# A change to a kernel

A Trainium2 kernel in raw Bass. Each change is traced through the code before it is run; then its result is given, and at the end why.

## The inputs

From the reference program:

~~~python
D_MODEL = 1024
BATCH = 1
SEQ = 256
DEPTH = 2
GRID_W = 64
CTX_LEN = 256
N_HEADS = D_MODEL // 128
HEAD_DIM = 64
V_DIM = 2 * HEAD_DIM
QK_WIDTH = N_HEADS * 2 * HEAD_DIM
V_WIDTH = N_HEADS * V_DIM
F_GROUPS = 4
F_WIDTH = D_MODEL // 2
F_GROUP_DIM = F_WIDTH // F_GROUPS
IN_WIDTH = 2 * QK_WIDTH + V_WIDTH + F_WIDTH
Q_BLOCK = 128
ROPE_THETA = 10000.0
ROPE_AXIS_DIM = HEAD_DIM // 2
ROPE_HALF = ROPE_AXIS_DIM // 2
ATTN_SCALE = HEAD_DIM ** -0.5
N_EXPERTS = 16
N_GROUPS = 4
EXPERTS_PER_GROUP = N_EXPERTS // N_GROUPS
TOP_K = 2
D_EXPERT = D_MODEL // 2
EPS = 1e-6
kernel_name = "hybrid_diffattn_fourier_groupmoe_dit"
_drawn_inputs = setup_inputs
def setup_inputs(seed: int = 0) -> dict:
    key = jax.random.key(seed)
    ks = jax.random.split(key, 24)
    f32 = jnp.float32
    L, D = DEPTH, D_MODEL
    nrm = lambda k, shape, s: jax.random.normal(k, shape, f32) * s
    return {
        "x": nrm(ks[0], (BATCH, SEQ, D), 1.0),
        "c": nrm(ks[1], (BATCH, D), 1.0),
        "ctx": nrm(ks[2], (BATCH, CTX_LEN, D), 1.0),
        "c_ctx": nrm(ks[3], (D,), 1.0),
        "w_ada": nrm(ks[4], (L, D, 6 * D), 0.5 * D ** -0.5),
        "b_ada": nrm(ks[5], (L, 6 * D), 0.02),
        "g_norm1": 1.0 + nrm(ks[6], (L, D), 0.02),
        "w_in": nrm(ks[7], (L, D, IN_WIDTH), D ** -0.5),
        "lam_qk": nrm(ks[8], (L, 4, HEAD_DIM), 0.1),
        "g_subln": 1.0 + nrm(ks[9], (L, V_DIM), 0.02),
        "w_attn_out": nrm(ks[10], (L, V_WIDTH, D), V_WIDTH ** -0.5),
        "w_four_out": nrm(ks[11], (L, F_WIDTH, D), F_WIDTH ** -0.5),
        "w_gate": nrm(ks[12], (L, D, 2 * D), D ** -0.5),
        "b_gate": nrm(ks[13], (L, 2 * D), 0.02),
        "w_out": nrm(ks[14], (L, D, D), D ** -0.5),
        "g_norm2": 1.0 + nrm(ks[15], (L, D), 0.02),
        "w_router": nrm(ks[16], (D, N_EXPERTS), D ** -0.5),
        "b_router": nrm(ks[17], (N_EXPERTS,), 0.01),
        "w_e_gate": nrm(ks[18], (L, N_EXPERTS, D, D_EXPERT), D ** -0.5),
        "w_e_up": nrm(ks[19], (L, N_EXPERTS, D, D_EXPERT), D ** -0.5),
        "w_e_down": nrm(ks[20], (L, N_EXPERTS, D_EXPERT, D), D_EXPERT ** -0.5),
        "g_final": 1.0 + nrm(ks[21], (D,), 0.02),
    }
def setup_inputs(seed=0):
    import zlib
    import numpy as np
    out = dict(_drawn_inputs(seed))
    spreads = {}
    factors = {'g_norm1': 4.028, 'lam_qk': 3.019, 'g_subln': 3.098, 'b_gate': 4.179, 'g_final': 2.75}
    for name, (base, spread) in spreads.items():
        noise = np.random.default_rng([zlib.crc32(name.encode()), seed]).standard_normal(out[name].shape)
        drawn = base * np.exp(spread * noise) if base else spread * noise
        out[name] = __import__('jax').numpy.asarray(drawn.astype(out[name].dtype))
    for name, factor in factors.items():
        out[name] = (out[name] * factor).astype(out[name].dtype)
    return out
~~~

## The kernel

This version passes the check below. Parts that the changes do not touch are left out, as marked.

~~~python
import math
from contextlib import ExitStack
import numpy as np
import concourse.bass as bass
from concourse import mybir
F32 = mybir.dt.float32
F32R = mybir.dt.float32r
I32 = mybir.dt.int32
U32 = mybir.dt.uint32
ACT = mybir.ActivationFunctionType
ALU = mybir.AluOpType
AX = mybir.AxisListType
P = 128
D = 1024
KT = D // P
T = 512
SEQ = 256
DEPTH = 2
# ... lines 19 to 22 left out
NE = 16
# ... lines 24 to 26 left out
ATT_SCALE = HD ** -0.5
BIG = 3.0e38
CK = 2
CW = 512
RAW = 8
SPL = 4
AG = 6 * D // CW
# ... lines 34 to 38 left out
AF = 12
WS = 4
BANKS = 7
# ... lines 42 to 49 stand in the diff
V_BADA, V_G1, V_G2, V_BG, V_SUB, V_GF, V_C = 0, 48, 56, 64, 80, 81, 89
V_ROWS = 105
C_ID, C_ONE, C_TRI = 0, 128, 256
C_RC, C_RS = 384, 640
C_CD = 896
C_CL, C_SL = 1152, 1664
# ... lines 56 to 59 left out
C_COLS = 2335
def constants():
    t = np.zeros((P, C_COLS), np.float64)
# ... lines 63 to 104 left out
def build(nc, x, c, ctx_tok, c_ctx, w_ada, b_ada, g_norm1, w_in, lam_qk, g_subln, w_attn_out,
          w_four_out, w_gate, b_gate, w_out, g_norm2, w_router, b_router, w_e_gate, w_e_up,
          w_e_down, g_final, consts, out):
# ... lines 108 to 110 left out
    def place(nbytes):
        o = at[0]
        at[0] += -(-nbytes // 32) * 32
        assert at[0] <= nc.sbuf_usable_end, (at[0], nc.sbuf_usable_end)
        return o
    def view(name, shape, dt, offset):
        return nc.alloc_sbuf_tensor_at(name, shape, dt, offset=offset)
    KB = 1024
    o_raw, o_hi, o_lo = place(RAW * 4 * KB), place(SPL * 4 * KB), place(SPL * 4 * KB)
# ... lines 120 to 126 stand in the diff
    A = view("att_a", [P, 2, T], F32, rX + 8 * KB)
    AT = view("att_at", [P, 2, T], F32, rX + 12 * KB)
    Hhi = view("h_hi", [P, KT, T], F32R, rH)
    Hlo = view("h_lo", [P, KT, T], F32R, rH + 16 * KB)
    O = view("o_tok", [P, 4, HEADS, P], F32, rH)
    whi8 = view("w_hi_more", [P, SPL, CK, CW], F32R, rH)
    wlo8 = view("w_lo_more", [P, SPL, CK, CW], F32R, rH + 16 * KB)
    h2T = view("h2_feat", [P, KT, T], F32, rH)
    h2tok = view("h2_tok", [P, 4, D], F32, rH + 16 * KB)
    QK = view("qk", [P, 2 * HEADS, T], F32, rQ)
    Zhi = view("z_hi", [P, FG, T], F32R, rQ)
    Zlo = view("z_lo", [P, FG, T], F32R, rQ + 8 * KB)
    OThi = view("ot_hi", [P, KT, T], F32R, rQ)
# ... lines 140 to 156 left out
    zrow = view("zrow", [P, D], F32, rQ + 28 * KB)
    ring16 = view("ring16", [P, 16, CK, CW], F32, o_raw)
    ring_h = view("ring_h", [P, 8, CK, CW], F32, rH)
    ring_g = view("ring_g", [P, 8, CK, CW], F32, rG)
    h2rows = view("h2_rows", [P, 2, D], F32, rQ)
    xT1 = view("xT1", [P, 2, KT, P], F32, rQ + 8 * KB)
    sg1 = view("sg1", [P, 2, DE // 2], F32, rQ + 16 * KB)
    he1 = view("he1", [P, 2, DE // 2], F32, rQ + 18 * KB)
    heT1 = view("heT1", [P, 2, 2, P], F32, rQ + 20 * KB)
    ytile1 = view("ytile1", [P, 2, CW], F32, rQ + 22 * KB)
    pick = view("pick", [P, 4, NE, P], F32R, rG)
    pick1 = view("pick1", [P, 4, NE, HC], F32, rG)
    outt = view("outt", [P, 2, D], F32, rG)
# ... lines 170 to 177 stand in the diff
    ot32 = view("ot32", [P, 2, T], F32, rV)
    sg = view("sg", [P, DE], F32, rV)
    gu = view("gu", [P, DE], F32, rV + 2 * KB)
# ... lines 181 to 187 left out
    tok0 = view("tok0", [P, 4, D], F32, rG)
    y1 = view("y1", [P, 4, D], F32, rG)
    token_major = view("token_major", [P, 4, D], F32, rV)
    ada_room = view("ada_room", [P, AF - AB, CK, CW], F32, rH)
    tsq = view("tok_sq", [P, D], F32, rG + 16 * KB)
    zsq = view("z_sq", [P, 2, D], F32, rQ + 8 * KB)
# ... lines 194 to 201 left out
    def small(name, shape, dt=F32):
        return view(name, shape, dt, place(int(np.prod(shape[1:])) * 4))
# ... lines 204 to 215 left out
    rstd = small("rstd", [P, 4])
    brb = small("brb", [P, NE])
    epst = small("epst", [P, 1])
    warmed = small("warmed", [P, 2])
    lamv = view("lamv", [P, 4 * DEPTH, HD], F32, rV + 2 * KB)
    lprod = view("lprod", [P, 2 * DEPTH, HD], F32, rV + 4 * KB)
    lsum = small("lsum", [P, 2 * DEPTH])
    lexp = small("lexp", [P, 2 * DEPTH])
    nlam = small("nlam", [P, DEPTH])
    gsub = small("gsub", [P, 1])
    amax = small("amax", [P, 2, 2])
    aneg = small("aneg", [P, 2, 2])
# ... lines 228 to 234 stand in the diff
    r_at = [rV]
    def passing(name, shape, dt=F32):
        o = r_at[0]
# ... lines 238 to 247 left out
    ta = passing("ta", [P, 4, NE])
# ... lines 249 to 271 left out
    ps = es.enter_context(nc.psum_tensor("ps", [P, 8, 512], F32))
# ... lines 273 to 281 left out
    def per_layer(*names):
        return [[sem(f"{name}_{i}") for i in range(DEPTH)] for name in names]
# ... lines 284 to 311 left out
    e_out = [[sem(f"e_out_{i}_{j}") for j in range(2)] for i in range(DEPTH)]
# ... lines 313 to 315 left out
    r_in = r_new[:FIRST_RAW] + raw_in + r_new[FIRST_RAW:]
    r_used, l_t, l_c = sem("r_used"), sem("l_t"), sem("l_c")
    e_xt, e_xh, e_xl, e_sig, e_he, e_ht, e_hh, e_hl, e_ya, e_yd = (
        sem(f"e_{k}") for k in ("xt", "xh", "xl", "sig", "he", "ht", "hh", "hl", "ya", "yd"))
    u_t, u_xa, u_xb, u_sg, u_he, u_ht, u_hc, u_y = e_xt, e_xh, e_xl, e_sig, e_he, e_ht, e_hl, e_ya
    f_go, f_in, f_dn, f_out, f_pe, f_act, f_dve = per_layer("f_go", "f_in", "f_dn", "f_out", "f_pe", "f_act", "f_dve")
    y_in = [sem(f"y_in{t}") for t in range(4)]
    y_sum = [sem(f"y_sum_{i}") for i in range(DEPTH)]
    z_first, z_put, z_sum, z_ss, z_std, out_ready, out_done = (
# ... lines 325 to 334 left out
    def chunk_of(i, s, ch):
        kind = s[0]
# ... lines 337 to 350 left out
    r_place = {c_: n_ for n_, c_ in enumerate(r_stream)}
    r_done = lambda kind, e: r_place[(kind, e, 3)] + 1
    def r_base(n):
        k = n % RING - FIRST_RAW
        return raw_value(exp0[1] - RAW + k, None, 0) if 0 <= k < RAW else 0
    def r_slot(n):
        k = n % RING
        if k < 6:
            return ring_g[:, k if k < 2 else k + 2, :, :]
        if k < 22:
            return ring16[:, k - FIRST_RAW, :, :]
        return ring_h[:, k - 18 if k < 26 else k - 26, :, :]
# ... lines 363 to 447 left out
        before = exp0[0] // WS if slot(n) < WS else 0
        v = 16 * (before + (n - exp0[0]) // RAW + 1)
        return v if it is None else v + it * (16 * (per // RAW))
    def load(sp, n, src, it=None, per=0):
# ... lines 452 to 458 left out
        for ch in range(4):
# ... lines 460 to 477 left out
    def split_hi(act, n, it=None, per=0):
# ... lines 479 to 481 left out
        act.activation(whi(n), raw[:, slot(n), :, :], ACT.Copy).then_inc(hi_ready, 1)
# ... lines 483 to 489 left out
    def last_bank(t):
        return ps[:, 5:7, :] if t == 0 else ps[:, 3:8:4, :]
# ... lines 492 to 495 left out
    def spread(ap, shape):
        return ap.to_broadcast(shape)
    def load_vectors(eng, i):
        rows = [(V_C, c[0], 8), (V_C + 8, c_ctx, 8), (V_BADA, b_ada[i], 48), (V_G1, g_norm1[i], 8),
                (V_G2, g_norm2[i], 8), (V_BG, b_gate[i], 16), (V_SUB, g_subln[i], 1), (V_GF, g_final, 8)]
        for r, src, k in rows:
            eng.dma_start((vrow, vrow1)[i][r:r + k, :], src.rearrange("(k p) -> k p", p=P)).then_inc(vec_in[i], 16)
    block = es.enter_context(nc.Block())
    @block.sync
    def _(sp):
        sp.dma_start(cst[:, 0:C_TRI], consts[:, 0:C_TRI]).then_inc(cst_in, 16)
        for s_, src in enumerate((ctx_tok, x)):
            sp.dma_start(tok0[:, 2 * s_:2 * s_ + 2, :], src[0].rearrange("(t p) n -> p t n", p=P)).then_inc(tok_in, 16)
        first4 = stream_of(0)[:WS]
        for n, (s, ch) in enumerate(first4):
            load(sp, n, chunk_of(0, s, ch))
        sp.dma_start(cst[:, C_TRI:], consts[:, C_TRI:]).then_inc(cst2_in, 16)
        for i in range(DEPTH):
# ... lines 514 to 518 left out
            def weights(n, w, e, it=None):
                for ch in range(4):
                    if w is w_e_down:
                        src = w[i, e, ch * P:(ch + 1) * P, :].rearrange("p (h n) -> p h n", h=2)
                    else:
                        src = w[i, e, CK * ch * P:CK * (ch + 1) * P, :].rearrange("(p k) n -> p k n", k=CK)
                    load(sp, n + ch, src, it, 24)
            if i == 0:
# ... lines 527 to 534 left out
                for e in (NE - 2, NE - 1):
                    weights(nb + EXP_CHUNKS * NE - 4 * (NE - e), w_e_down, e)
            else:
                for n, (kind, e, ch) in enumerate(r_stream):
                    if n == 0:
                        sp.wait_ge(m_l, KT * i + KT)
                    elif FIRST_RAW <= n < FIRST_RAW + RAW:
                        sp.wait_ge(lo_ready, nb - RAW + n - FIRST_RAW + 1)
                    elif n == FIRST_RAW + RAW:
                        sp.wait_ge(w_used, nb)
                    elif n == RING - 4:
# ... lines 546 to 552 stand in the diff
                            "(p k) n -> p k n", k=CK)
                    sp.dma_start(r_slot(n), src).then_inc(r_in[n % RING], 16)
            sp.wait_ge(rt_loc, i + 1)
            over = sp.value_load(most[0:1, 0:1], min_val=0, max_val=T)
            nt = len(tiles[i])
            with sp.If(over > CAP[i]):
                if i == 0:
                    sp.wait_ge(lo_ready, exp0[i] + NE * EXP_CHUNKS)
                else:
                    sp.wait_ge(r_used, len(r_stream))
                with sp.Fori(0, NE) as e:
                    first = sp.value_load(starts[0:1, bass.ds(e, 1)], min_val=0, max_val=2 * T)
                    for r in range(nt):
# ... lines 566 to 572 left out
                        sp.dma_start(raw[:, 0:4, :, :].rearrange("p s k n -> p (s k n)").rearrange("p (k n) -> p k n", n=D),
                                     w_e_down[i, e].rearrange("(k p) n -> p k n", p=P)).then_inc(f_dn[i], 16)
# ... lines 575 to 578 left out
        for t in range(2):
            sp.wait_ge(out_ready, t + 1)
            sp.dma_start(out[0, t * P:(t + 1) * P, :], outt[:, t, :]).then_inc(out_done, 16)
        sp.wait_ge(out_done, 32)
    @block.gpsimd
    def _(pool):
        pool.memset(cond[:, :, :], 0.0).then_inc(filled, 1)
        pool.memset(epst[:, :], EPS).then_inc(filled, 1)
        pool.memset(zrow[:, :], 0.0).then_inc(filled, 1)
        for b in range(5):
            load_ada(pool, b)
            if b == AF // AB - 1:
                load_vectors(pool, 1)
                pool.dma_start(lamv[:, :, :], lam_qk.rearrange("(a l) m d -> a (l m) d", a=1)
                               .to_broadcast([P, 4 * DEPTH, HD])).then_inc(lam_in, 16)
# ... lines 594 to 601 left out
        for i in range(DEPTH):
# ... lines 603 to 615 left out
            if i == 0:
# ... lines 617 to 623 left out
                def store(e):
                    pool.wait_ge(e_ya, NE * i + e + 1)
                    pool.wait_ge(e_yd, NE * i + e + 1)
                    if e:
                        pool.wait_ge(e_out[i][(e - 1) % 2], 16 * ((e + 1) // 2))
                        pool.sem_inc(y_free, 1)
                    pool.indirect_dma_start(ybuf, bass.IndirectOffsetOnAxis(ap=row_of[0:cap, e:e + 1], axis=0),
                                            ytile[0:cap, e % 2, :], None,
                                            bounds_check=ROWS - 1, oob_is_err=False).then_inc(e_out[i][e % 2], 16)
# ... lines 633 to 643 left out
                for j in range(2):
                    pool.wait_ge(e_out[i][j], 16 * (NE // 2))
            else:
                def store(e):
                    pool.wait_ge(u_y, NE + e + 1)
                    pool.indirect_dma_start(yhalf, bass.IndirectOffsetOnAxis(ap=row_of[:, e:e + 1], axis=0),
                                            ytile1[:, e % 2, :], None,
                                            bounds_check=2 * ROWS - 1, oob_is_err=False).then_inc(e_out[i][e % 2], 16)
                pool.wait_ge(rt_loc, i + 1)
                pool.wait_ge(pad_out, 16 * (ROWS // P))
# ... lines 654 to 661 stand in the diff
                                                bass.IndirectOffsetOnAxis(ap=loc[:, s, t:t + 1], axis=0)).then_inc(y_in[t], 16)
            if i:
                over = pool.value_load(most[0:1, 0:1], min_val=0, max_val=T)
            with pool.If(over > CAP[i]):
# ... lines 666 to 684 left out
                if i:
                    pool.wait_ge(z_first, 2)
                    for t in tiles[i]:
                        for s, dst in enumerate((y1L, y2L)):
                            pool.indirect_dma_start(dst[:, t - 2, :], None, yrows[i][0:2 * P * len(tiles[i]), :],
                                                    bass.IndirectOffsetOnAxis(ap=loc[:, s, t:t + 1], axis=0)).then_inc(y_in[t], 16)
            if i == 0:
                for t in (2, 3, 0, 1):
                    for s, dst in enumerate((y1, y2)):
                        pool.indirect_dma_start(dst[:, t, :], None, yrows[i][0:2 * P * len(tiles[i]), :],
                                                bass.IndirectOffsetOnAxis(ap=loc[:, s, t:t + 1], axis=0)).then_inc(y_in[t], 16)
    @block.tensor
    def _(pe):
        def turn_vectors(i, src):
            take_tile(pe, ("vec", i))
            pe.wait_ge(vec_in[i], 16 * 8)
            pe.transpose(bank(("vec", i))[:, 0:V_ROWS], src[0:V_ROWS, :], ident[0:V_ROWS, 0:V_ROWS]).then_inc(tile_done, 1)
# ... lines 702 to 709 left out
        def ada_chunk(b, ch):
            layer, g = ADA_GROUPS[b]
            part = ada_part_of(b)
# ... lines 713 to 715 left out
            if first and part:
                pe.wait_ge(ada_rows, part)
# ... lines 718 to 725 left out
        def ada_turn(part):
            take_tile(pe, ("ada", part))
            pe.wait_ge(ada_rows, part + 1)
# ... lines 729 to 767 left out
        def by_weights(n, ch, keys_, c0, moving, chunks):
            pe.wait_ge(lo_ready, n + 1)
            for k in range(CK):
                kt = CK * ch + k
# ... lines 772 to 780 left out
        def by_tokens(n, ch, keys_):
            pe.wait_ge(lo_ready, n + 1)
            for k in range(CK):
                kt = CK * ch + k
# ... lines 785 to 873 left out
        for i in range(DEPTH):
# ... lines 875 to 879 left out
            for (s, ch), n in place_of[i].items():
                kind = s[0]
# ... lines 882 to 977 left out
            def into_hidden(n, e, m_, it=None):
# ... lines 979 to 983 left out
                for ch in range(4):
                    pe.wait_ge(lo_ready, scaled(n + ch + 1, it, 24))
                    for k in range(CK):
                        kt = CK * ch + k
# ... lines 988 to 1005 left out
            def turn_pair(p):
# ... lines 1007 to 1010 left out
                for k in range(KT):
                    d0 = (k // CK) * CK * P + k % CK
                    for t in tl:
                        m = pe.matmul(ps[:, 5 + k // 4, (k % 4) * P:(k % 4 + 1) * P], h2rows[:, t - 2, d0:d0 + CK * P - 1:CK],
                                      pick1[:, t, 2 * p:2 * p + 2, :], start=t == tl[0], stop=t == tl[-1],
                                      skip_group_check=True)
                m.then_inc(u_t, 1)
            def into_hidden1(kind, e):
# ... lines 1019 to 1023 left out
                for ch in range(4):
                    n = r_place[(kind, e, ch)]
                    pe.wait_ge(r_in[n % RING], r_base(n) + 16 * (n // RING + 1))
                    for k in range(CK):
                        kt = CK * ch + k
# ... lines 1029 to 1033 left out
                    m.then_inc(r_used, 1)
            def turn_hidden1(e):
                pe.wait_ge(u_he, NE + e + 1)
                if e:
                    pe.wait_ge(u_hc, NE + e)
# ... lines 1039 to 1041 left out
            def down1(e):
                pe.wait_ge(u_hc, NE + e + 1)
                if e >= 2:
                    pe.wait_ge(u_y, NE + e - 1)
                for ch in range(4):
                    n = r_place[("d", e, ch)]
                    pe.wait_ge(r_in[n % RING], r_base(n) + 16 * (n // RING + 1))
                    for q in range(2):
                        m = pe.matmul(ps[HC * q:HC * (q + 1), 3 + e % 2, :],
                                      heT1[:, e % 2, ch % 2, HC * (ch // 2):HC * (ch // 2 + 1)], r_slot(n)[:, q, :],
                                      start=ch == 0, stop=ch == 3, skip_group_check=True)
                    m.then_inc(r_used, 1)
            def last_rows(k):
                if k:
                    pe.wait_ge(l_c, k)
                if k == 0:
                    for f in range(KT):
# ... lines 1059 to 1069 stand in the diff
                    for f in range(4 * (r % 2), 4 * (r % 2) + 4):
                        src = (X[:, f, SEQ:SEQ + P], X[:, f, SEQ + P:T], spread(mod[1][:, 40 + f, 0:1], [P, P]),
# ... lines 1072 to 1087 stand in the diff
                    into_hidden(nb + 8 * e, e, 0)
                    later_ids(1 + 2 * e)
                    if e:
# ... lines 1091 to 1108 left out
                pe.wait_ge(e_yd, cb + NE)
            else:
                turn_pair(0)
# ... lines 1112 to 1118 stand in the diff
                    if e % 2 and e < NE - 1:
                        turn_pair((e + 1) // 2)
                    if e == 0:
# ... lines 1122 to 1141 stand in the diff
                        m = pe.transpose(ps[:, 4 + k // 4, (k % 4) * P:(k % 4 + 1) * P], xg[:, 0, k * P:(k + 1) * P], ident)
                    m.then_inc(f_pe[i], 1)
                    pe.wait_ge(f_dve[i], r * 5 + 1)
# ... lines 1145 to 1167 left out
    def _(act):
# ... lines 1169 to 1172 left out
        def norm_squares(name, c0, ready, ks=range(KT)):
# ... lines 1174 to 1176 left out
            for k in ks:
# ... lines 1178 to 1180 left out
                act.activation(sq[:, k % 2, c0:T], X[:, k, c0:T], ACT.Square).then_inc(n_sq, 1)
        def norm_apply(name, c0, scale, bias, split):
            o, os = KT * norms[name], KT * split_norms.index(name) if split else 0
            for k in range(KT):
# ... lines 1185 to 1188 left out
                dst = hf[:, k % 2] if split else h2T[:, k]
# ... lines 1190 to 1193 left out
                if split:
                    act.wait_ge(n_hf, o + k + 1)
                    act.activation(Hhi[:, k, :], hf[:, k % 2, :], ACT.Copy).then_inc(n_hi, 1)
        def side_squares(name):
            c0, c1, _ = side_cols[name]
            warm(ACT.Sqrt)
            for k in range(KT):
# ... lines 1201 to 1203 left out
                act.activation(sq1[:, k, :], X[:, k, c0:c1], ACT.Square).then_inc(n_sq, 1)
        def side_rms(name):
# ... lines 1206 to 1208 left out
            act.activation(std1[:, :], bank(key)[:, c0:c1], ACT.Sqrt, bias=epst[:, 0:1], scale=1.0 / D).then_inc(free_act, 1)
        def side_apply(name, k):
# ... lines 1211 to 1214 left out
            act.activation(hf1[:, k % 2, :], xn1[:, k % 2, :], ACT.Identity, scale=sc1[1][:, k, s:s + 1],
                           bias=mod[1][:, k, s:s + 1]).then_inc(n_hf, 1)
# ... lines 1217 to 1221 left out
        def empty_step(i, s):
            c0, kind = col0[i], s[0]
            if kind in ("WF", "WO"):
                return
            for t in range(4):
# ... lines 1227 to 1242 left out
                else:
# ... lines 1244 to 1246 left out
                    m = act.activation((GA if kind == "GA" else G)[:, b, c0:T], bank(key)[:, c0:T], ACT.Sigmoid,
                                       bias=vec[i][:, off:off + 1])
                m.then_inc(free_act, 1)
        def attention(i):
# ... lines 1251 to 1253 left out
            for j in range(len(its) + 4):
                if j == len(its):
                    warm(ACT.Sqrt)
                if j < len(its):
# ... lines 1258 to 1261 left out
                    for m_ in range(2):
                        act.activation(E[:, b, m_, 0:keys(q)], ps[:, 2 * b + m_, 0:keys(q)], ACT.Exp,
                                       bias=aneg[:, b, m_:m_ + 1], scale=ATT_SCALE,
                                       accum_out=asum[:, b, m_:m_ + 1]).then_inc(a_exp, 1)
# ... lines 1266 to 1285 left out
            for h in range(HEADS):
# ... lines 1287 to 1290 left out
                act.activation(ot32[:, h % 2, col0[i]:T], bank(key)[:, col0[i]:T], ACT.Identity,
                               scale=gsub[:, 0:1]).then_inc(free_act, 1)
# ... lines 1293 to 1319 left out
        for ch in range(4):
# ... lines 1321 to 1324 left out
        for i in range(DEPTH):
# ... lines 1326 to 1374 left out
            for half in range(2):
                for t in tiles[i]:
                    key = (i, "h2", t, half)
                    wait_tile(act, key)
                    rows = h2rows[:, t - 2, :] if i else h2tok[:, t, :]
                    act.activation(rows[:, half * CW:(half + 1) * CW], bank(key), ACT.Copy).then_inc(free_act, 1)
                    if half and i == 0:
                        wait_emptied(act, key)
                        act.dma_start(hbuf[t * P:(t + 1) * P, :], rows).then_inc(h_out, 16)
            nb, cb, cap = exp0[i], NE * i, CAP[i]
            def tokens_hi(e):
                act.wait_ge(e_xt, cb + e + 1)
                act.activation(turned(xhi, cap), turned_ps(4, 2, cap), ACT.Copy).then_inc(e_xh, 1)
# ... lines 1388 to 1395 left out
            def hidden_hi(e):
                act.wait_ge(e_ht, cb + e + 1)
                act.activation(turned(hehi, cap), turned_ps(6, 1, cap), ACT.Copy).then_inc(e_hh, 1)
            def result(n, e, j, it=None):
                act.wait_ge(w_used, scaled(n, it, 24))
                act.wait_ge(y_free, e + 1)
                act.activation(ytile[0:cap, j, 0:CW], ps[0:cap, 2, :], ACT.Copy).then_inc(e_ya, 1)
            def tokens_a(p):
                act.wait_ge(u_t, NE + p + 1)
                if p >= 2:
                    act.wait_ge(r_used, r_done("u", 2 * p - 3))
                act.activation(xT1[:, p % 2, 0:4, :].rearrange("p k t -> p (k t)"), ps[:, 5, :], ACT.Copy).then_inc(u_xa, 1)
            def gated1(e):
                act.wait_ge(r_used, r_done("g", e))
# ... lines 1410 to 1442 left out
            else:
                tokens_a(0)
                for e in range(NE):
# ... lines 1446 to 1448 left out
                    if e == 0 or 2 <= e < ROWSTEPS + 1:
                        k = e - 1 if e else 0
# ... lines 1451 to 1462 stand in the diff
                    act.wait_ge(f_pe[i], r * 4 + 2)
# ... lines 1464 to 1474 stand in the diff
        def link(ins):
            chain[0] += 1
            ins.then_inc(dve_chain, 1)
            dve.wait_ge(dve_chain, chain[0])
        def stt(o, a, s, b, op0, op1):
            return dve.scalar_tensor_tensor(out=o, in0=a, scalar=s, in1=b, op0=op0, op1=op1)
        def side_inverse(name):
            wait_emptied(dve, (1, "n1") if name == "n1_1" else (1, "n1c"))
            link(dve.reciprocal(rinv1[:, :], std1[:, :]))
# ... lines 1484 to 1492 left out
        def weigh_results(ts):
            for t in ts:
                dve.wait_ge(y_in[t], 32)
                link(dve.tensor_scalar(y1[:, t, :], y1[:, t, :], gates[:, 0, t:t + 1], None, ALU.mult))
                stt(y2[:, t, :], y2[:, t, :], gates[:, 1, t:t + 1], y1[:, t, :], ALU.mult, ALU.add).then_inc(y_sum[0], 1)
        def add_results(side):
            a_, b_, cd = side_cols["n1_1" if side == "yL" else "n1c"]
            for k in range(KT):
                key = (side, k)
                wait_tile(dve, key)
                stt(X[:, k, a_:b_], bank(key)[:, a_:b_], mod[0][:, 40 + k, cd:cd + 1], X[:, k, a_:b_],
                    ALU.mult, ALU.add).then_inc(free_dve, 1)
# ... lines 1505 to 1516 left out
        def adaln(part, i, g0, g1, done):
# ... lines 1518 to 1528 left out
            bias = vec[i][:, V_BADA + b0:V_BADA + b1].unsqueeze(2)
# ... lines 1530 to 1536 left out
        def empty_step(i, s, half=1):
            c0, kind = col0[i], s[0]
# ... lines 1539 to 1684 left out
        def experts_tokens(i):
# ... lines 1686 to 1699 left out
            def slot_ids(g):
                key = (i, "ids", g)
                wait_tile(dve, key)
                dve.tensor_scalar(ids[:, 0:4], bank(key)[:, 0:8:2], float(FAR), None, ALU.add).then_inc(free_dve, 1)
# ... lines 1704 to 1716 left out
        def later_ids(g):
            dve.wait_ge(ids_done, g)
            dve.tensor_scalar(ids[:, 4 * g:4 * g + 4], ps[:, 7, 0:8:2], float(FAR), None, ALU.add).then_inc(ids_out, 1)
        def places(i):
# ... lines 1721 to 1731 left out
            for s, oh in enumerate((oh1, oh2)):
                link(dve.tensor_tensor(v(ta), v(oh), v(pos), ALU.mult))
                link(dve.tensor_reduce(loc_f[:, s, t0:], v(ta), AX.X, ALU.add))
            slot_of = C_ROW if i == 0 else C_SLOT
            link(dve.tensor_scalar(past[:, :], count, cst[:, slot_of:slot_of + 1], 4.0 * FAR, ALU.is_le, ALU.mult))
            if i == 0:
                stt(row_of[:, :], start_f[:, :], cst[:, C_ROW:C_ROW + 1], past[:, :], ALU.add, ALU.add)
            else:
                link(stt(past[:, :], start_f[:, :], 2.0, past[:, :], ALU.mult, ALU.add))
                dve.tensor_scalar(row_of[:, :], past[:, :], cst[:, C_ROW2:C_ROW2 + 1], None, ALU.add)
            if i:
                for s, (oh, part) in enumerate(((oh1, ta), (oh2, tb))):
                    ins = dve.tensor_tensor(v(part), v(oh), spread(gates[:, s, t0:].unsqueeze(2), [P, nt, NE]), ALU.mult)
# ... lines 1745 to 1752 stand in the diff
        def empty_vectors(i):
            wait_tile(dve, ("vec", i))
            dve.tensor_copy(vec[i][:, :], bank(("vec", i))[:, 0:V_ROWS]).then_inc(free_dve, 1)
# ... lines 1756 to 1765 left out
        dve.reciprocal(rstd[:, :], std4[:, :]).then_inc(t_ss, 1)
        for ch in range(4):
# ... lines 1768 to 1772 left out
        for i in range(DEPTH):
# ... lines 1774 to 1785 left out
            else:
# ... lines 1787 to 1791 left out
                dve.tensor_reduce(lsum[:, :], lprod[:, :, :], AX.X, ALU.add).then_inc(lam_s, 1)
# ... lines 1793 to 1841 left out
            def result(n, e, j, it=None):
                dve.wait_ge(w_used, scaled(n, it, 24))
                dve.wait_ge(y_free, e + 1)
                dve.tensor_copy(ytile[0:cap, j, CW:D], ps[0:cap, 3, :]).then_inc(e_yd, 1)
            def tokens_b(p):
                dve.wait_ge(u_t, NE + p + 1)
                if p >= 2:
                    dve.wait_ge(r_used, r_done("u", 2 * p - 3))
                dve.tensor_copy(xT1[:, p % 2, 4:8, :].rearrange("p k t -> p (k t)"), ps[:, 6, :]).then_inc(u_xb, 1)
            def hidden1(e):
                dve.wait_ge(r_used, r_done("u", e))
# ... lines 1853 to 1856 left out
            def hidden_copy(e):
                dve.wait_ge(u_ht, NE + e + 1)
                if e >= 2:
                    dve.wait_ge(r_used, r_done("d", e - 2))
                dve.tensor_copy(heT1[:, e % 2, :, :].rearrange("p c t -> p (c t)"), ps[:, 2, 0:2 * P]).then_inc(u_hc, 1)
            def result1(e):
                if e == 0:
                    dve.wait_ge(l_c, 1)
                dve.wait_ge(r_used, r_done("d", e))
                if e >= 2:
                    dve.wait_ge(e_out[i][e % 2], 16 * (e // 2))
                dve.tensor_tensor(ytile1[:, e % 2, :], ps[:, 3 + e % 2, :], ga_half[:, :], ALU.mult).then_inc(u_y, 1)
            def gathered(t):
                link(stt(y1L[:, t, :], y1L[:, t, :], gates[:, 0, 2 + t:3 + t], token_major[:, t, :], ALU.mult, ALU.add))
                stt(y1L[:, t, :], y2L[:, t, :], gates[:, 1, 2 + t:3 + t], y1L[:, t, :], ALU.mult, ALU.add).then_inc(z_first, 1)
# ... lines 1872 to 1904 left out
                hidden_lo(NE - 1)
                result(n + 8, NE - 1, 1)
            else:
# ... lines 1908 to 1930 stand in the diff
                    dve.wait_ge(f_pe[i], r * 4 + 1)
                    dve.tensor_copy(xT32[:, :, :].rearrange("p k t -> p (k t)"),
                                    ps[:, 4:6, :].rearrange("p b n -> p (b n)")).then_inc(f_dve[i], 1)
# ... lines 1934 to 1937 left out
                    dve.wait_ge(f_pe[i], r * 4 + 3)
                    dve.tensor_copy(fhT[:, :, :].rearrange("p k t -> p (k t)"), ps[:, 6, :]).then_inc(f_dve[i], 1)
# ... lines 1940 to 1946 stand in the diff
                        for j, (y, x_) in enumerate(((y1L, token_major[:, t, :]), (y2L, y1L[:, t, :]))):
                            dve.tensor_tensor(y[:, t, :], y[:, t, :], token_major[:, 2, :], ALU.mult).then_inc(f_dve[i], 1)
                            dve.wait_ge(f_dve[i], did + 5 * t + 2 * j + 1)
                            stt(y1L[:, t, :], y[:, t, :], gates[:, j, 2 + t:3 + t], x_, ALU.mult, ALU.add).then_inc(f_dve[i], 1)
                            dve.wait_ge(f_dve[i], did + 5 * t + 2 * j + 2)
                        dve.memset(last_bank(t), 0.0).then_inc(f_dve[i], 1)
                        dve.wait_ge(f_dve[i], did + 5 * t + 5)
# ... lines 1954 to 1967 stand in the diff
        "w_e_down", "g_final"]
def kernel(**inputs):
    import concourse.bacc as bacc
# ... lines 1971 to 1973 left out
    for name in _INS:
        a = np.ascontiguousarray(inputs[name])
        arrays[f"in_{name}"] = a
        args.append(nc.dram_tensor(f"in_{name}", a.shape, mybir.dt.from_np(a.dtype), kind="ExternalInput").ap())
    arrays["in_consts"] = constants()
    args.append(nc.dram_tensor("in_consts", (P, C_COLS), F32, kind="ExternalInput").ap())
# ... lines 1980 to 1983 left out
~~~

## The check

Each version is built for the chip and then run in the instruction-level simulator with its race detector on. The run must end, and the outputs must be finite and agree with the reference within bounds. A version can fail by a data race, a semaphore race, a deadlock, NaN or inf, wrong values, a read of memory that it has not written, or a refusal by the build. The simulator fills memory that was never written with NaN and refuses most reads of bytes that still belong to an earlier tile.

## Change 1, to the kernel above

~~~diff
--- before.py
+++ after.py
@@ -42,8 +42,8 @@
 EXP_CHUNKS = 12
 CAP = (128, 64)
 HC = 64
-HELD = NE - 2
-ROWSTEPS = 10
+HELD = NE - 3
+ROWSTEPS = 11
 FIRST_RAW = 6
 RING = 30
 FAR = 1024
@@ -120,7 +120,8 @@
     raw = view("w_raw", [P, RAW, CK, CW], F32, o_raw)
     whi4 = view("w_hi", [P, SPL, CK, CW], F32R, o_hi)
     wlo4 = view("w_lo", [P, SPL, CK, CW], F32R, o_lo)
-    cst = view("cst", [P, C_COLS], F32, place(C_COLS * 4))
+    o_cst = place(C_COLS * 4)
+    cst = view("cst", [P, C_COLS], F32, o_cst)
     rX, rH, rQ, rV, rG = place(16 * KB), place(32 * KB), place(32 * KB), place(16 * KB), place(32 * KB)
     X = view("x_feat", [P, KT, T], F32, rX)
     E = view("att_e", [P, 2, 2, T], F32, rX)
@@ -170,8 +171,8 @@
     y2L = view("y2_last", [P, 2, D], F32, rX)
     y1L = view("y1_last", [P, 2, D], F32, rX + 8 * KB)
     ga_half = view("ga_half", [P, CW], F32, rQ + 26 * KB)
-    put_back = view("put_back", [P, 2, 2, P], F32, rQ + 28 * KB)
-    weighed = view("weighed", [P, 2, 2, 2, HC], F32, rQ + 30 * KB)
+    put_back = view("put_back", [P, NE - HELD, 2, P], F32, rQ + 28 * KB)
+    weighed = view("weighed", [P, 2, NE - HELD, 2, HC], F32, o_cst + 4 * C_CL)
     V = view("v_tok", [P, 4, D], F32, rV)
     FT = view("f_feat", [P, FG, T], F32, rV)
     osq = view("o_sq", [P, 4, P], F32, rH + 16 * KB)
@@ -228,7 +229,7 @@
     asum = small("asum", [P, 2, 2])
     arec = small("arec", [P, 4, 2])
     arec1 = small("arec1", [P, 2])
-    zss = small("zss", [P, 3, 2])
+    zss = small("zss", [P, 5, 2])
     oss = small("oss", [P, 4 * HEADS])
     ostd = small("ostd", [P, 4 * HEADS])
     orin = small("orin", [P, 4 * HEADS])
@@ -546,7 +547,10 @@
                         wait_emptied(sp, (i, "h2", 3, 1))
                     elif n >= RING:
                         sp.wait_ge(r_used, n - RING + 1)
-                    if kind == "d":
+                    if kind == "d" and e == NE - 1:
+                        src = w_e_down[i, e, 2 * (ch % 2) * P:2 * (ch % 2 + 1) * P, (ch // 2) * CW:(ch // 2 + 1) * CW].rearrange(
+                            "(k p) n -> p k n", p=P)
+                    elif kind == "d":
                         src = w_e_down[i, e, ch * P:(ch + 1) * P, :].rearrange("p (h n) -> p h n", h=2)
                     else:
                         src = (w_e_gate if kind == "g" else w_e_up)[i, e, CK * ch * P:CK * (ch + 1) * P, :].rearrange(
@@ -654,8 +658,8 @@
                 for e in range(HELD):
                     store(e)
                 for j in range(2):
-                    pool.wait_ge(e_out[i][j], 16 * (HELD // 2))
-                pool.wait_ge(l_c, ROWSTEPS - 1)
+                    pool.wait_ge(e_out[i][j], 16 * ((HELD + 1 - j) // 2))
+                pool.wait_ge(l_c, ROWSTEPS - 2)
                 for t in tiles[i]:
                     for s, dst in enumerate((y1L, y2L)):
                         pool.indirect_dma_start(dst[:, t - 2, :], None, yrows[i][0:2 * P * len(tiles[i]), :],
@@ -1059,11 +1063,12 @@
                         h0 = HC * (f // 4)
                         m = pe.matmul(ps[h0:h0 + HC, 7, (f % 4) * P:(f % 4 + 1) * P], spread(mod[1][:, 40 + f, 0:1], [P, HC]), ident,
                                       start=True, stop=True, skip_group_check=True)
-                elif k == ROWSTEPS - 1:
+                elif k >= ROWSTEPS - 2:
                     pe.wait_ge(rt_loc, i + 1)
-                    for t in range(2):
-                        for j in range(2):
-                            m = pe.transpose(ps[:, 7, (2 * t + j) * P:(2 * t + j + 1) * P],
+                    j0 = 2 * (k - ROWSTEPS + 2)
+                    for j in range(j0, min(j0 + 2, NE - HELD)):
+                        for t in range(2):
+                            m = pe.transpose(ps[:, 7, (2 * (j - j0) + t) * P:(2 * (j - j0) + t + 1) * P],
                                              weighed[:, t, j, :, :].rearrange("p c s -> p (c s)"), ident)
                 else:
                     r = k - 1
@@ -1072,16 +1077,29 @@
                                spread(vec[0][:, V_GF + f:V_GF + f + 1], [P, P]))[r // 2]
                         m = pe.transpose(ps[:, 7, (f % 4) * P:(f % 4 + 1) * P], src, ident)
                 m.then_inc(l_t, 1)
-            def put(e):
-                pe.wait_ge(u_y, NE + e + 1)
+            def put(e, q):
+                pe.wait_ge(u_y, NE + (NE + q if e == NE - 1 else NE - 1))
                 pe.wait_ge(l_c, ROWSTEPS)
                 for t in range(2):
-                    for q in range(2):
-                        m = pe.matmul(last_bank(t)[:, q, :], put_back[HC * q:HC * (q + 1), t, e - HELD, :],
-                                      ytile1[HC * q:HC * (q + 1), e % 2, :], start=e == HELD, stop=e == NE - 1,
-                                      skip_group_check=True)
-                    if e == NE - 1:
-                        m.then_inc(z_put, 1)
+                    m = pe.matmul(last_bank(t)[:, q, :], put_back[HC * q:HC * (q + 1), e - HELD, t, :],
+                                  ytile1[HC * q:HC * (q + 1), e % 2, :], start=e == HELD, stop=e == NE - 1,
+                                  skip_group_check=True)
+                if e == NE - 1 or (e == HELD and q):
+                    m.then_inc(z_put, 1)
+            def down_last():
+                pe.wait_ge(u_hc, NE + NE)
+                pe.wait_ge(u_y, NE + NE - 2)
+                for ch in range(4):
+                    n, q = r_place[("d", NE - 1, ch)], ch // 2
+                    pe.wait_ge(r_in[n % RING], r_base(n) + 16 * (n // RING + 1))
+                    for k in range(2):
+                        kt = 2 * (ch % 2) + k
+                        m = pe.matmul(ps[HC * q:HC * (q + 1), 3 + (NE - 1) % 2, :],
+                                      heT1[:, (NE - 1) % 2, kt % 2, HC * (kt // 2):HC * (kt // 2 + 1)], r_slot(n)[:, k, :],
+                                      start=kt == 0, stop=kt == 3, skip_group_check=True)
+                    m.then_inc(r_used, 1)
+                    if ch == 3:
+                        put(NE - 1, 0)
             if i == 0:
                 for e in range(2):
                     turn_tokens(e, e)
@@ -1112,7 +1130,9 @@
                 for e in range(NE):
                     into_hidden1("g", e)
                     if e == NE - 1:
-                        put(HELD)
+                        for held in (HELD, HELD + 1):
+                            for q in range(2):
+                                put(held, q)
                     elif e:
                         turn_hidden1(e - 1)
                     into_hidden1("u", e)
@@ -1122,20 +1142,20 @@
                         last_rows(0)
                     elif 2 <= e < ROWSTEPS + 1:
                         last_rows(e - 1)
-                    if e == HELD:
+                    if e == NE - 2:
                         turn_hidden1(e)
-                    if 1 <= e <= HELD:
+                    if 1 <= e <= NE - 2:
                         down1(e - 1)
-                    if e == HELD:
+                    if e == NE - 2:
                         down1(e)
                 turn_hidden1(NE - 1)
-                down1(NE - 1)
-                put(NE - 1)
+                down_last()
+                put(NE - 1, 1)
             over = pe.value_load(most[0:1, 0:1], min_val=0, max_val=T)
             with pe.If(over > CAP[i]):
                 if i == DEPTH - 1:
                     pe.wait_ge(l_c, ROWSTEPS)
-                    pe.wait_ge(u_y, NE + NE)
+                    pe.wait_ge(u_y, NE + NE + 1)
                 with pe.Fori(0, NE * len(tiles[i])) as r:
                     pe.wait_ge(f_in[i], r * 48 + 48)
                     for k in range(KT):
@@ -1451,12 +1471,12 @@
                         if k == 0:
                             dst = ga_half[:, :]
                             act.wait_ge(rt_loc, i + 1)
-                        elif k == ROWSTEPS - 1:
-                            dst = put_back[:, :, :, :].rearrange("p t j n -> p (t j n)")
+                        elif k >= ROWSTEPS - 2:
+                            dst = put_back[:, 2 * (k - ROWSTEPS + 2):min(2 * (k - ROWSTEPS + 2) + 2, NE - HELD), :, :].rearrange("p j t n -> p (j t n)")
                         else:
                             dst = token_major[:, (k - 1) // 2, ((k - 1) % 2) * CW:((k - 1) % 2 + 1) * CW]
                         act.wait_ge(l_t, k + 1)
-                        act.activation(dst, ps[:, 7, :], ACT.Copy).then_inc(l_c, 1)
+                        act.activation(dst, ps[:, 7, 0:2 * P if k == ROWSTEPS - 1 else CW], ACT.Copy).then_inc(l_c, 1)
             over = act.value_load(most[0:1, 0:1], min_val=0, max_val=T)
             with act.If(over > CAP[i]):
                 with act.Fori(0, NE * len(tiles[i])) as r:
@@ -1464,11 +1484,19 @@
                     act.activation(fsg[:, :], ps[:, 0, :], ACT.Sigmoid).then_inc(f_act[i], 1)
                     act.wait_ge(f_dve[i], r * 5 + 5)
         warm(ACT.Sqrt)
-        for t in range(2):
-            act.wait_ge(z_sum, t + 1)
-            act.activation(zsq[:, t, :], y1L[:, t, :], ACT.Square, accum_out=zss[:, 0, t:t + 1]).then_inc(z_ss, 1)
-            act.wait_ge(z_ss, t + 1)
-            act.activation(zss[:, 1, t:t + 1], zss[:, 0, t:t + 1], ACT.Sqrt, bias=epst[:, 0:1], scale=1.0 / D).then_inc(z_std, 1)
+        for q in range(2):
+            for t in range(2):
+                part = slice(q * CW, (q + 1) * CW)
+                act.wait_ge(z_sum, 2 * q + t + 1)
+                act.activation(zsq[:, t, part], y1L[:, t, part], ACT.Square, accum_out=zss[:, q, t:t + 1]).then_inc(z_ss, 1)
+                if q == 0:
+                    act.wait_ge(z_ss, 2 * t + 1)
+                    act.activation(zss[:, 2, t:t + 1], zss[:, 0, t:t + 1], ACT.Identity, bias=epst[:, 0:1],
+                                   scale=1.0 / D).then_inc(z_ss, 1)
+                else:
+                    act.wait_ge(z_ss, 5 + t)
+                    act.activation(zss[:, 3, t:t + 1], zss[:, 1, t:t + 1], ACT.Sqrt, bias=zss[:, 2, t:t + 1],
+                                   scale=1.0 / D).then_inc(z_std, 1)
     @block.vector
     def _(dve):
         chain = [0]
@@ -1745,8 +1773,8 @@
                 link(ins)
                 link(dve.tensor_tensor(v(ta), v(ta), v(tb), ALU.add))
                 for t in range(2):
-                    dve.tensor_tensor(weighed[:, t, :, :, :], spread(pick1[:, 2 + t, HELD:, :].unsqueeze(2), [P, 2, 2, HC]),
-                                      spread(ta[:, 2 + t, HELD:].unsqueeze(2).unsqueeze(3), [P, 2, 2, HC]), ALU.mult)
+                    dve.tensor_tensor(weighed[:, t, :, :, :], spread(pick1[:, 2 + t, HELD:, :].unsqueeze(2), [P, NE - HELD, 2, HC]),
+                                      spread(ta[:, 2 + t, HELD:].unsqueeze(2).unsqueeze(3), [P, NE - HELD, 2, HC]), ALU.mult)
             dve.tensor_copy(loc[:, :, t0:], loc_f[:, :, t0:])
             dve.tensor_copy(starts[:, :], start_f[:, :])
             dve.tensor_copy(most[:, :], most_f[:, :]).then_inc(rt_loc, 1)
@@ -1908,23 +1936,26 @@
                 tokens_b(0)
                 places(i)
                 for e in range(NE):
-                    if 1 <= e <= HELD:
+                    if 1 <= e <= NE - 2:
                         hidden_copy(e - 1)
                     hidden1(e)
                     if e % 2 and e < NE - 1:
                         tokens_b((e + 1) // 2)
-                    if e == HELD:
+                    if e == NE - 2:
                         hidden_copy(e)
-                    if 1 <= e <= HELD:
+                    if 1 <= e <= NE - 2:
                         result1(e - 1)
-                    if e == HELD:
+                    if e == NE - 2:
                         result1(e)
                 hidden_copy(NE - 1)
-                dve.wait_ge(y_in[2], 32 * DEPTH)
-                gathered(0)
-                result1(NE - 1)
-                dve.wait_ge(y_in[3], 32 * DEPTH)
-                gathered(1)
+                for t in range(2):
+                    dve.wait_ge(y_in[2 + t], 32 * DEPTH)
+                    gathered(t)
+                dve.wait_ge(z_put, 1)
+                for q in range(2):
+                    rows = slice(HC * q, HC * (q + 1))
+                    dve.wait_ge(r_used, r_done("d", NE - 1) - 2 + 2 * q)
+                    dve.tensor_tensor(ytile1[rows, 1, :], ps[rows, 4, :], ga_half[rows, :], ALU.mult).then_inc(u_y, 1)
             over = dve.value_load(most[0:1, 0:1], min_val=0, max_val=T)
             with dve.If(over > CAP[i]):
                 with dve.Fori(0, NE * len(tiles[i])) as r:
@@ -1940,7 +1971,7 @@
                     dve.wait_ge(f_pe[i], r * 4 + 4)
                     dve.tensor_copy(ytile[:, 0, :], ps[:, 2:4, :].rearrange("p b n -> p (b n)")).then_inc(f_dve[i], 1)
                 if i:
-                    dve.wait_ge(z_put, 2)
+                    dve.wait_ge(z_put, 3)
                     did = 5 * NE * len(tiles[i])
                     for t in range(2):
                         dve.wait_ge(y_in[2 + t], 32 * DEPTH + 32)
@@ -1954,14 +1985,15 @@
             if i == DEPTH - 1:
                 continue
         dve.wait_ge(z_first, 2)
-        for t in range(2):
-            z = y1L[:, t, :].rearrange("p (q n) -> p q n", q=2)
-            dve.wait_ge(z_put, t + 1)
-            dve.tensor_tensor(z, last_bank(t), z, ALU.add).then_inc(z_sum, 1)
+        for q in range(2):
+            dve.wait_ge(z_put, 2 + q)
+            for t in range(2):
+                z = y1L[:, t, q * CW:(q + 1) * CW]
+                dve.tensor_tensor(z, last_bank(t)[:, q, :], z, ALU.add).then_inc(z_sum, 1)
         for t in range(2):
             dve.wait_ge(z_std, t + 1)
-            link(dve.reciprocal(zss[:, 2, t:t + 1], zss[:, 1, t:t + 1]))
-            stt(outt[:, t, :], y1L[:, t, :], zss[:, 2, t:t + 1], token_major[:, 3, :], ALU.mult, ALU.mult).then_inc(out_ready, 1)
+            link(dve.reciprocal(zss[:, 4, t:t + 1], zss[:, 3, t:t + 1]))
+            stt(outt[:, t, :], y1L[:, t, :], zss[:, 4, t:t + 1], token_major[:, 3, :], ALU.mult, ALU.mult).then_inc(out_ready, 1)
     es.close()
 _INS = ["x", "c", "ctx", "c_ctx", "w_ada", "b_ada", "g_norm1", "w_in", "lam_qk", "g_subln", "w_attn_out",
         "w_four_out", "w_gate", "b_gate", "w_out", "g_norm2", "w_router", "b_router", "w_e_gate", "w_e_up",
~~~

### Trace

1. The diff, hunk by hunk.
 - `HELD` 14→13, `ROWSTEPS` 10→11.
 - `cst` gets a named offset.
 - `put_back` becomes [P,3,2,P] at rQ+28K; `weighed` becomes [P,2,3,2,64] over `cst` columns from `C_CL`.
 - `zss` grows to [P,5,2].
 - SP loads expert 15's down weights by column halves.
 - Pool waits on `e_out` and `l_c` change.
 - PE: `last_rows` has two weighed steps; `put(e, q)`, `down_last`, loop conditions and the overflow wait on `u_y` change.
 - ACT: copies for k=9 and k=10; squares by half.
 - DVE: `weighed` writes, the loop tail, halved `result1`, `z_sum` by half, the new reciprocal row.

2. Sizes. `put_back`: 3·2·128·4 = 3072 B, at rQ+28K to 31K, inside rQ's 32K. `ga_half` is 26K–28K. `zrow` is [P, D] at rQ+28K, 4096 B, and shared that range before; it feeds the pad stores, and pool waits `pad_out` before its layer 1 stores. `put_back` is first written by ACT at k=9, e=10. The last pad store's order relative to ACT: e=10 needs ytile1 slots freed through `e_out` (result1(e≥2) waits it), and pool issues those stores after `pad_out`. Closed.

3. `weighed`: 2·3·2·64·4 = 3072 B = 768 columns, from 1152 to 1920. `C_CL` is 1152–1663 and `C_SL` 1664–2175, so it covers all of CL and half of SL. Are they still read? They are the 512-wide DFT tables of the Fourier step; layer 1's use by PE precedes its attention output, hence h2, routing and `places(1)`, which depend on those results. `C_ROW`, `C_SLOT`, `C_ROW2` are small columns from 2176 upward (2335 total) and survive. If a table between 1152 and 1920 were read in layer 1's routing it would break; the names show only CL and SL there. Chain to DVE: X after mixing comes from PE matmuls that follow the DFT in PE order. Closed on the printed names.

4. `weighed` before its read: PE waits `rt_loc` ≥ 2; DVE's `most` copy increments after both tensor_tensors. The increment is on a later DVE instruction of the same engine, as in the old code; two intermediate copies lie between. The shape of `spread(pick1[:, 2+t, 13:, :].unsqueeze(2), [P,3,2,64])` fits `weighed[:, t]` [P,3,2,64]. `ta[:, 2+t, 13:]` gives [P,3]. DVE operands have four dimensions with the partition, legal.

5. `last_rows`. k=9: j0=0, j in 0,1; t in 0,1; columns (2j+t)·128, filling 512. k=10: j0=2, j=2, columns 0–255. ACT: k=9 goes to `put_back[:,0:2]`, 512 elements in (j,t,n) order, matching. k=10 goes to `put_back[:,2:3]`, 256, from `ps[:,7,0:256]`. The transposed partition is c·64+s, so half q holds rows HC·q. k range: PE loop 2≤e<12 gives e−1 = 1..10, and 0 at e=0; 11 steps. ACT matches with e<12. Rows k=1..8 fill four token_major rows. k=9 is no longer a token step. Closed.

6. Pool. HELD=13 stores experts 0..12: even 7, odd 6. Waits 16·((14−j)//2): j=0 → 112, j=1 → 13//2=6 → 96. Correct. `l_c` ≥ 9 guards what? y2L/y1L lie in rX, read as X by `last_rows` k=1..4 only; l_c ≥ 9 means k=0..8 were copied. k=9,10 read `weighed`, not X. Closed.

7. result1 for e=13 waits `e_out[1][1]` ≥ 16·6=96: experts 1,3,..,11 are 6. Good. e=14: `e_out[1][0]` ≥ 112, experts 0..12. Good. e=15 is replaced: writes ytile1 slot 1, held by expert 13's result, which PE reads in put(13,·). DVE waits `z_put` ≥ 1, incremented on put(HELD, q=1)'s last matmul. PE completes in order, so put(13,0) is done as well. Expert 14 is in slot 0, unaffected.

8. `put` order on PE. At e=15 between g and u: put(13,0), put(13,1), put(14,0), put(14,1), each waiting `u_y` ≥ 16+15=31, i.e. results 0..14. Before: result1(14) runs on DVE at e=14 after result1(13). DVE e=14: hidden_copy(13), hidden1(14), hidden_copy(14), result1(13), result1(14). PE e=14: g, turn_hidden1(13), u, [no turn_pair], last_rows not, turn_hidden1(14), down1(13), down1(14). down1(14) waits `u_y` ≥ 16+13=29: results 0..12. Bank 4 is expert 13, bank 3 expert 14. Consistent. Result 14 waits e_out for expert 12's store: pool store(12) waits u_y ≥ 29; fine. Base: u_y aliases `e_ya`, with 16 from layer 0.

9. Banks. `last_bank(0)` is 5,6; `last_bank(1)` is `ps[:,3:8:4]`, banks 3 and 7. Put(·) to bank 3 (t=1,q=0) at e=15: bank 3 held expert 14's result, and u_y ≥ 31 says it was read. Expert 15's down uses bank 4. Bank 7 waits l_c ≥ 11, all copied. Banks 5,6 held xT pairs: turn_pair(7) is issued at e=13, copied by tokens_a/b(7) before. Is that copy ordered? into_hidden1("g",14) must wait it for its operands; unseen lines but PE needs `u_xa/u_xb`. Do g/u hidden banks 0,1 stay apart, and turn_hidden in 2. Yes.

10. Accumulation: each region starts with start=True at e=13, over bank × quadrants of a full 128 partition output. Each (t,q) has its own bank: 5,6,3,7. No clash. In down_last, q=0 writes partitions 0–63 of bank 4 with start at kt=0, q=1 partitions 64–127; different quadrants. DVE reads rows 0–63 of bank 4 once `r_used` reaches done−2, which is after chunk 1; meanwhile PE writes rows 64–127 of bank 4. The Trainium skill's PSUM page says different quadrants of a bank may be accessed at once. Would the race detector object? By bank × quadrant it would not, and bytes are disjoint by partition.

11. `r_done("d",15)` is place of ch 3 +1 = N. N−2 is after ch 1. `r_used` increments in PE order, one each per chunk. PE's down_last: ch 0,1 q=0; ch 2,3 q=1. Good, provided the stream ends in d15's four chunks in ch order. The final g15/u15 chunks precede. down1(14) is consumed before g15; order unchanged from before? Old order: HELD=14 conditions equal NE−2, so unchanged.

12. put(15,0) is inside ch==3, after the increment. Waits u_y ≥ 16+15=31?? `NE + q` for e==15: NE+(16+0)=32, result 15's first half is increment 32. q=1: 33. Overflow wait NE+NE+1=33. Good. DVE's first half needs r_used N−2, no cycle. `z_put`: 1 at HELD, 2 at (15,0), 3 at (15,1). m is the t=1 matmul, bank 3 or 7. DVE waits 2+q. Good. PE reads `ytile1[0:64,1]` while DVE writes rows 64–127; disjoint. The put matmul with start=False reads partitions 64q: row groups of K=64. put(·,0) and put(·,1) write different banks. Is bank 4 written by row tile 64 and others? heT1 operands have K=128. Fine.

13. SP's d15 source: rows 256·(ch%2)..+256, columns 512·(ch//2)..+512, `(k p) n -> p k n`, so k block is kt=2(ch%2)+k, row kt·128+p. heT1 index: old down1 for chunk ch of rows ch·128 used `[ch%2, 64·(ch//2)]`; new uses kt identically. `r_slot(n)[:, k]` is 512 columns of half q. Correct.

14. The DVE tail: gathered(0), gathered(1) wait for y_in. Pool's gather needs e_out and l_c ≥ 9, both met without DVE later work. ring use: does gathered need PE? No. PE put(15,0) waits on DVE, which waits pool; no cycle. gathered reads token_major rows 0,1; written by k=1..4, and l_c≥9 precedes y_in. y1L in rX: X reads done. In gathered, the second stt is not linked, incrementing z_first; its reader waits z_first 2.

15. Final norm. z_sum order: q0t0, q0t1, q1t0, q1t1 → 2q+t+1. z_ss counts: q0: square→1, identity→2, square→3, identity→4; waits 1 and 3 match. q1: square t0→5, sqrt increments z_std; square t1→6. Waits 5, 6. Row 2 bias holds ss0/D+eps, z_ss ≥ 4 is implied by 5+t on an in-order engine. Sqrt(ss1/D + row2) is right. Output stt reads y1L of both halves after z_std. `zsq` is rQ+8K..16K over xT1: xT1's two slots span rQ+8K..16K. ACT now squares q=0 once z_sum ≥ 1, while PE may be in put(15,1), which reads `put_back` and ytile1, not xT1. u15 finished before. z_sum 1 follows z_put 2, later than u15. Closed.

16. z_sum q=0 reads banks 5 and 3 while PE writes put(15,1) to banks 6, 7: distinct. Yet DVE order: both result halves precede z_sum, so put(15,1) overlaps. y1L writes are DVE's; z aliasing closed. `outt` in rG: over r_slot ring_g and pick1; written after z_std, which follows z_put 3. Overflow branch: `did` waits count f_dve only; `memset(last_bank)` follows z_put 3. Overflow branch lines reading `cst` identity remain at column 0.

17. Weighing: the extent of CL/SL reads is inferred. Riskiest new access is the `weighed` overlay on `cst` columns 1152–1919, closed by PE's DFT of layer 1 preceding `rt_loc`. Next is bank 4's shared use, closed by quadrants. The forecast is a pass.

Verdict before the run: it passes the check (chance of passing: 81 in 100).

### Result

The version passed the check.

## Why change 1 passed

A near version failed with a data race:

~~~text
PsumBankConflict: PSUM bank conflict (core 0): DVE READ(ps) and the earlier PE WRITE(ps) both use PSUM bank 3, partitions 0-31, and nothing orders them: the earlier instruction is PE instruction #6454 and engine DVE is only synchronized with PE instructions through #6436.
Prior Instruction I-8708 :  PE Matmult out=[dt.float32@ps_set+1536:[[4096, 128], [1, 512]]] in=[dt.float32@ytile1_94_set+512:[[1024, 64], [1, 512]], dt.float32@put_back_101_set+128:[[768, 64], [1, 128]]] start_tensor_calc=True stop_tensor_calc=False tile_size=(64, 128) tile_position=(0, 0) 
[cut]
~~~

From that version to this one:

~~~diff
--- before.py
+++ after.py
@@ -1079,5 +1079,5 @@
                 m.then_inc(l_t, 1)
             def put(e, q):
-                pe.wait_ge(u_y, NE + e + 1 + (q if e == NE - 1 else 0))
+                pe.wait_ge(u_y, NE + (NE + q if e == NE - 1 else NE - 1))
                 pe.wait_ge(l_c, ROWSTEPS)
                 for t in range(2):
~~~

The place most easily broken is PSUM bank 3. Expert 14's down product is written to `ps[:, 3 + e % 2, :]`, so bank 3, and DVE reads it in `result1(14)`. The first `put` for expert 13 writes the same bank, because `last_bank(1)` is `ps[:, 3:8:4, :]`, banks 3 and 7.

With `NE = 16` the passing `put` waits for `u_y` ≥ 16 + 15 = 31 for every expert but the last. That count covers the results of experts 0 to 14, so DVE has finished reading bank 3.

The near version waited for `NE + e + 1`, which is 30 for expert 13 and covers only experts 0 to 13. Its message fits exactly: output offset 1536 is bank 3; `put_back` offset 128 is j=0, t=1; `ytile1` offset 512 is slot 1; 64 rows at position (0, 0) are q=0. That is `put(13, 0)`, t=1. The message does not name the DVE read, but the repair changes only expert 13's wait, from 30 to 31, and increment 31 is `result1(14)`, which reads bank 3.

The deciding rule is that two engines on one bank and quadrant need an order. The message applies it, and the PSUM page states it for the chip, where such a collision raises an error. The ordering count comes from the code. A chip run of either version is not run.

The trace in hindsight. The forecast was right. Steps 8 and 9 decide it: the wait is 31, and "bank 3 held expert 14's result, and u_y ≥ 31 says it was read", which is the exact point where the near version failed. Step 12 first writes "16+15=31??" for `put(15, 0)`; the value is 16 + (16 + 0) = 32, and the same step corrects it. The other recounted numbers stand. Step 5's remark that "k=9 is no longer a token step" is false as history: with `ROWSTEPS = 10` the old code already used k=9 for `weighed`, and the token steps were k=1 to 8 in both versions; nothing later rests on it. Step 3 rests on left-out lines for the last use of `C_CL` and `C_SL`; step 9 infers the left-out waits for `u_xa` and `u_xb`, and the hidden banks 0 and 1. The pass settles these doubts for the simulator, and also step 10's doubt whether the checker accepts disjoint halves of bank 4.

To carry over. When the held-back matmuls write a PSUM bank that earlier served as a rotating result bank, check that their wait counts the last engine read of that bank, not merely the result they take as operand.
